# A change to a kernel

A Trainium2 kernel in Tile. Each change is traced through the code before it is run; then its result is given, and at the end why.

## The inputs

From the reference program:

~~~python
D_MODEL = 2048
BATCH = 1
SEQ = 512
DEPTH = 1
HEAD_DIM = 128
N_HEADS = D_MODEL // HEAD_DIM
N_FOX_HEADS = N_HEADS // 2
N_NSA_HEADS = N_HEADS - N_FOX_HEADS
NSA_GROUP = 4
NSA_KV_HEADS = N_NSA_HEADS // NSA_GROUP
D_MIX = (N_FOX_HEADS + N_NSA_HEADS) * HEAD_DIM
CMP_BLOCK = 32
CMP_STRIDE = 16
SLC_BLOCK = 64
SLC_TOPK = 16
WINDOW = 512
Q_BLOCK = 128
D_FF = -(-8 * D_MODEL // (3 * 256)) * 256
RMS_EPS = 1e-6
NEG_INF = -1e30
FORCE_SCORE = 1e9
FOX_W = N_FOX_HEADS * HEAD_DIM
NSA_W = N_NSA_HEADS * HEAD_DIM
KV_W = NSA_KV_HEADS * HEAD_DIM
IN_SPLITS = (FOX_W, FOX_W, FOX_W, N_FOX_HEADS, NSA_W, KV_W, KV_W, KV_W, KV_W, KV_W, KV_W, 3 * N_NSA_HEADS)
IN_WIDTH = sum(IN_SPLITS)
kernel_name = "hybrid_fox_nsa_parallel_heads"
_drawn_inputs = setup_inputs
def setup_inputs(seed: int = 0) -> dict:
    key = jax.random.key(seed)
    ks = jax.random.split(key, 20)
    f32 = jnp.float32
    nrm = lambda k, shape, s: jax.random.normal(k, shape, f32) * s
    gain = lambda k, shape: 1.0 + 0.02 * jax.random.normal(k, shape, f32)
    L = DEPTH
    return {
        "x": nrm(ks[0], (BATCH, SEQ, D_MODEL), 1.0),
        "attn_norm": gain(ks[1], (L, D_MODEL)),
        "w_in": nrm(ks[2], (L, D_MODEL, IN_WIDTH), D_MODEL ** -0.5),
        "fox_forget_bias": 3.0 + 0.5 * jax.random.normal(ks[3], (L, N_FOX_HEADS), f32),
        "fox_q_norm": gain(ks[4], (L, HEAD_DIM)),
        "fox_k_norm": gain(ks[5], (L, HEAD_DIM)),
        "nsa_q_norm": gain(ks[6], (L, HEAD_DIM)),
        "cmp_k_norm": gain(ks[7], (L, HEAD_DIM)),
        "slc_k_norm": gain(ks[8], (L, HEAD_DIM)),
        "win_k_norm": gain(ks[9], (L, HEAD_DIM)),
        "cmp_pos_k": nrm(ks[10], (L, CMP_BLOCK, HEAD_DIM), 0.02),
        "cmp_pos_v": nrm(ks[11], (L, CMP_BLOCK, HEAD_DIM), 0.02),
        "cmp_w_k": nrm(ks[12], (L, CMP_BLOCK, HEAD_DIM, HEAD_DIM), (CMP_BLOCK * HEAD_DIM) ** -0.5),
        "cmp_w_v": nrm(ks[13], (L, CMP_BLOCK, HEAD_DIM, HEAD_DIM), (CMP_BLOCK * HEAD_DIM) ** -0.5),
        "w_out": nrm(ks[14], (L, D_MIX, D_MODEL), D_MIX ** -0.5),
        "ffn_norm": gain(ks[15], (L, D_MODEL)),
        "w_gate": nrm(ks[16], (L, D_MODEL, D_FF), D_MODEL ** -0.5),
        "w_up": nrm(ks[17], (L, D_MODEL, D_FF), D_MODEL ** -0.5),
        "w_down": nrm(ks[18], (L, D_FF, D_MODEL), D_FF ** -0.5),
    }
def setup_inputs(seed=0):
    import zlib
    import numpy as np
    out = dict(_drawn_inputs(seed))
    spreads = {}
    factors = {'attn_norm': 4.775,
     'fox_q_norm': 8.0,
     'fox_k_norm': 8.0,
     'nsa_q_norm': 8.0,
     'cmp_k_norm': 8.0,
     'slc_k_norm': 8.0,
     'win_k_norm': 8.0,
     'cmp_pos_k': 31.684,
     'cmp_pos_v': 25.34,
     'ffn_norm': 3.953}
    for name, (base, spread) in spreads.items():
        noise = np.random.default_rng([zlib.crc32(name.encode()), seed]).standard_normal(out[name].shape)
        drawn = base * np.exp(spread * noise) if base else spread * noise
        out[name] = __import__('jax').numpy.asarray(drawn.astype(out[name].dtype))
    for name, factor in factors.items():
        out[name] = (out[name] * factor).astype(out[name].dtype)
    return out
~~~

## The kernel

This version passes the check below. Parts that the changes do not touch are left out, as marked.

~~~python
from contextlib import ExitStack
import concourse.bass as bass
import concourse.tile as tile
from concourse import mybir
from concourse._compat import with_exitstack
from concourse.masks import make_identity
F32 = mybir.dt.float32
FR = mybir.dt.float32r
AF = mybir.ActivationFunctionType
OP = mybir.AluOpType
AX = mybir.AxisListType
PSUM = bass.MemoryType.PSUM
PACE = mybir.DependencyInfo(mybir.DependencyClass.Sync, mybir.DependencyReason.DATA)
P = 128
D = 2048
T = 512
NK = D // P
HD = 128
NH = 8
NB = T // P
DFF = 5632
NF = DFF // P
NJ = NF // 2
NG = 4
HALF = 8
SCALE = HD ** -0.5
EPS = 1e-6
BIG = 1e30
FAR = 1e33
V_FQ, V_FK, V_NQ, V_CK, V_SK, V_WK = range(6)
V_AN = 6
V_FN = V_AN + NK
V_PK = V_FN + NK
V_PV = V_PK + 32
V_N = V_PV + 32
POFF = (0, 128, 384, 768)
TOFF = (0, 512, 1024, 896)
PROD = ((1, 2, 0, 0), (6, 1, 1, 0), (0, 0, 2, 0), (5, 5, 0, 1), (3, 4, 1, 1), (4, 3, 2, 1), (2, 6, 3, 0))
FORM = 2 * 7 * 256
OFF_BIG = (0,) * 16
OFF_FORM = 48
SHIFT = 8
SKEW = 48
UW = 4 * T + 64
KT = T + 32
FIN = 7
WSLOT = 2 * HALF * P + P
DOWN1 = ((2, 2, 0, 0), (0, 0, 0, 1), (1, 3, 1, 0), (3, 1, 1, 1))
DOWN2 = ((2, 2, 1, 0), (0, 1, 0, 0), (1, 0, 0, 1))
UNITS = 2 * NJ
NOX = 8
WARM = 8
@with_exitstack
def hybrid_layer(ctx: ExitStack, tc: tile.TileContext, xT, vec, ffb, wfirst, wgate, win, cmpw, wout, wgu, wdn, out):
    nc = tc.nc
    pinned = [False]
    def pin(ins):
        return tc.keep_in_program_order(ins) if pinned[0] else ins
    def tt(*args, op):
        return pin(nc.vector.tensor_tensor(*args, op=op))
    def act(*args, **kw):
        return pin(nc.scalar.activation(*args, **kw))
    def load(dst, src):
        return pin(nc.sync.dma_start(dst, src))
    pers = ctx.enter_context(tc.tile_pool(name="pers", bufs=1))
    att = ctx.enter_context(ExitStack())
    ctx.enter_context(tc.tile_pool(name="pad", bufs=1, side="right")).tile([P, 112], F32, name="pad")
    wst_ = ctx.enter_context(ExitStack())
    wpl = wst_.enter_context(tc.tile_pool(name="wpl", bufs=1, side="right"))
    oxp = att.enter_context(tc.tile_pool(name="oxp", bufs=1))
    ap_ = att.enter_context(tc.tile_pool(name="att", bufs=1))
    ps = ctx.enter_context(tc.tile_pool(name="ps", bufs=1, space=PSUM))
    nc.scalar.preload_act_table_set("natural_log_exp_and_others")
    vt = pers.tile([P, V_N], F32, name="vt")
    bigm = pers.tile([P, 16 * 2 * T + 128], FR, name="bigm")
    def big(i):
        at = i * 2 * T + OFF_BIG[i]
        return bigm[:, at:at + 2 * T].rearrange("p (s t) -> p s t", s=2)
    dr = ctx.enter_context(tc.tile_pool(name="dr", bufs=1, space=bass.MemoryType.DRAM))
    wsum = [dr.tile([P, 2, T], F32, name=f"wsum{u}") for u in range(UNITS)]
    def weight_sums():
        for u0 in range(0, UNITS, 2):
            for u in (u0, u0 + 1):
                for i in range(2):
                    yield wsum[u][:, i], wdn[u, :, i * T:(i + 1) * T], {}
            for u in (u0, u0 + 1):
                for i in range(2):
                    yield wsum[u][:, i], wdn[u, :, 3 * T:], {"accum_op": OP.add}
    wsums = weight_sums()
    def sum_weights(after):
        step = next(wsums, None)
        if step is not None:
            d = nc.gpsimd.dma_start(step[0], step[1], **step[2])
            tc.add_manual_dep(d.ins, after.ins.name, PACE)
    def ftile(name):
        return pers.tile([P, T], F32, tag="f", name=name, bufs=4)
    def split(dst, src, scale=None, neg=None):
        if scale is None:
            act(dst[:, 0], src, AF.Copy)
            tt(dst[:, 1], src, dst[:, 0].bitcast(F32), op=OP.subtract)
        else:
            nc.scalar.activation(dst[:, 0], src, AF.Copy, scale=scale)
            nc.vector.scalar_tensor_tensor(dst[:, 1], src, scale, dst[:, 0].bitcast(F32),
                                           op0=OP.mult, op1=OP.subtract)
    def load_w(src, name, skew=0):
        n = src.shape[-1]
        st = wpl.tile([P, HALF * P], F32, tag="ws", name=f"ws_{name}", bufs=3)
        load(st[:, :n], src)
        wp = wpl.tile([P, WSLOT], FR, tag="wp", name=f"wp_{name}", bufs=2)
        wp = wp[:, skew:skew + 2 * HALF * P].rearrange("p (s c) -> p s c", s=2)
        split(wp[:, :, :n], st[:, :n])
        return wp
    def mm3(o, lh, ll, rh, rl, start, stop):
        nc.tensor.matmul(o, lh, rh, start=start, stop=False)
        nc.tensor.matmul(o, lh, rl, start=False, stop=False)
        nc.tensor.matmul(o, ll, rh, start=False, stop=stop)
    def run(steps):
        for _ in steps:
            pass
    def weave(main, sides, at=0):
        done = [0] * len(sides)
        for i, _ in enumerate(main, at + 1):
            for s, (lo, hi, n, gen) in enumerate(sides):
                while done[s] < n and i >= lo + (hi - lo) * done[s] / n:
                    next(gen, None)
                    done[s] += 1
    def gemm_steps(o, srcs, mov, name):
        k = 0
        for j, src in enumerate(srcs):
            wp = load_w(src, f"{name}_{j}")
            for kk in range(src.shape[-1] // P):
                s = slice(kk * P, (kk + 1) * P)
                mm3(o, wp[:, 0, s], wp[:, 1, s], mov[k][:, 0, :], mov[k][:, 1, :],
                    k == 0, k == len(mov) - 1)
                k += 1
                yield
        assert k == len(mov)
    def gemm(*args):
        run(gemm_steps(*args))
    nc.scalar.dma_start(vt, vec)
    def v1(i):
        return vt[:, i:i + 1]
    ident = pers.tile([P, P], F32, name="ident")
    make_identity(nc, ident)
    onesf = ftile("onesf")[:, :P]
    nc.vector.memset(onesf, 1.0)
    ones = pers.tile([P, P], FR, name="ones")
    nc.vector.tensor_copy(ones, onesf)
    def rsqrt(dst, src, n, tmp):
        nc.scalar.activation(dst, src, AF.Ln, scale=1.0 / n, bias=EPS)
        nc.scalar.activation(dst, dst, AF.Exp, scale=-0.5)
        nc.scalar.activation(tmp, dst, AF.Square)
        nc.vector.scalar_tensor_tensor(tmp, src, n * EPS, tmp, op0=OP.add, op1=OP.mult)
        nc.vector.tensor_scalar(tmp, tmp, -0.5 / n, 1.5, op0=OP.mult, op1=OP.add)
        nc.vector.tensor_tensor(dst, dst, tmp, op=OP.mult)
    def colsum(o, src, fr):
        split(fr, src)
        nc.tensor.matmul(o, ones, fr[:, 0], start=True, stop=False)
        nc.tensor.matmul(o, ones, fr[:, 1], start=False, stop=True)
    xg = []
    acc = pers.tile([P, T], F32, name="acc")
    rstd = pers.tile([P, T], F32, name="rstd")
    def row_rstd(name):
        fr = ap_.tile([P, 2, T], FR, tag="fr", name=f"fr_{name}")
        o = ps.tile([P, T], F32, tag="m", name=f"ps_{name}")
        colsum(o, acc, fr)
        rsqrt(rstd, o, float(D), ftile(f"tmp_{name}"))
    dc = ap_.tile([P, NB, 32], F32, name="dc")
    nc.gpsimd.iota(dc, pattern=[[P, NB], [-16, 32]], base=-31, channel_multiplier=1, allow_small_or_imprecise_dtypes=True)
    mc = ap_.tile([P, NB, 32], F32, name="mc")
    nc.vector.tensor_scalar(mc, dc, 0.0, None, op0=OP.is_ge)
    nc.gpsimd.affine_select(dc, dc, pattern=[[P, NB], [-16, 32]], compare_op=OP.is_ge, fill=FAR, base=-31, channel_multiplier=1)
    gneg = ap_.tile([P, 2], F32, name="gneg")
    nc.vector.tensor_scalar_mul(gneg[:, 0:1], v1(V_FQ), -SCALE)
    nc.vector.tensor_scalar_mul(gneg[:, 1:2], v1(V_NQ), -SCALE)
    nproj = [0]
    live = {}
    rT = ap_.tile([P, NB], F32, name="rT")
    e2 = ap_.tile([P, NB], F32, name="e2")
    def token_rstd():
        o = ps.tile([P, T], F32, tag="m", name="ps_rT")
        for i in range(NB):
            nc.tensor.transpose(o[:, i * P:(i + 1) * P], rstd[:, i * P:(i + 1) * P], ident)
        nc.vector.tensor_copy(rT, o[:, ::P])
        nc.vector.tensor_tensor(e2, rT, rT, op=OP.mult)
        nc.vector.reciprocal(e2, e2)
        nc.vector.tensor_scalar_mul(e2, e2, HD * EPS)
    def scaled(z, name):
        t = oxp.tile([P, T], F32, tag="ox", name=f"t_{name}", bufs=NOX)
        nc.vector.tensor_tensor(t, z, rstd, op=OP.mult)
        return t
    def unit(z, name, src, per, width, n, done):
        groups = len(z)
        for j in range(NK // per):
            wp = load_w(src[j], f"{name}_{j}", SKEW)
            for g in range(groups):
                for kk in range(per):
                    k = j * per + kk
                    w = slice(kk * width, kk * width + n)
                    for b in range(NB // groups):
                        c = slice((g * NB // groups + b) * P, (g * NB // groups + b + 1) * P)
                        o = z[g][:, b]
                        nc.tensor.matmul(o, xg[k][:, 0, c], wp[:, 0, w], start=(k == 0 and b == 0), stop=False,
                                         skip_group_check=True)
                        nc.tensor.matmul(o, xg[k][:, 0, c], wp[:, 1, w], start=False, stop=False, skip_group_check=True)
                        nc.tensor.matmul(o, xg[k][:, 1, c], wp[:, 0, w], start=False, stop=(k == NK - 1),
                                         skip_group_check=True)
                    if groups == 2 or kk % 2:
                        yield
                if j == NK // per - 1:
                    done(g)
    def pair_steps(name, done):
        i = nproj[0]
        nproj[0] += 1
        z = [ps.tile([P, 2, 2 * P], F32, tag="g", name=f"ps_{name}{g}", bufs=2) for g in range(2)]
        yield from unit(z, name, win[i], 4, 2 * P, 2 * P, lambda g: done(g, z[g]))
    def spare(name, dtype=F32):
        return oxp.tile([P, 5 * T], dtype, tag="x5", name=name)
    def spare_unit(name):
        return spare(name, FR)
    def unit_tile(name):
        return ap_.tile([P, UW], FR, tag="u", name=name, bufs=4)
    def normed(na, nb, ga, gb, tile=unit_tile):
        t = ap_.tile([P, NB, 2, P], F32, tag="tk", name=f"t_{na}")
        st = ap_.tile([P, 3, NB, 2], F32, tag="sn", name=f"sn_{na}", bufs=2)
        w, y, v = st[:, 0], st[:, 1], st[:, 2]
        def done(g, z):
            c = slice(2 * g, 2 * g + 2)
            nc.scalar.activation(t[:, c].rearrange("p b a d -> p b (a d)"), z, AF.Copy)
            sq = ftile(f"sq_{na}{g}")
            nc.scalar.activation(sq, z.rearrange("p b c -> p (b c)"), AF.Square)
            nc.vector.tensor_reduce(w[:, c], sq.rearrange("p (b a d) -> p b a d", b=2, a=2), axis=AX.X, op=OP.add)
        yield from pair_steps(na, done)
        def finish():
            nc.vector.tensor_tensor(w, w, e2[:, :, None].to_broadcast([P, NB, 2]), op=OP.add)
            nc.scalar.activation(y, w, AF.Ln, scale=1.0 / HD)
            nc.scalar.activation(y, y, AF.Exp, scale=-0.5)
            nc.vector.scalar_tensor_tensor(v, w, -0.5 / HD, y, op0=OP.mult, op1=OP.mult)
            nc.vector.tensor_tensor(v, v, y, op=OP.mult)
            nc.vector.scalar_tensor_tensor(y, v, 1.5, y, op0=OP.add, op1=OP.mult)
            nc.vector.tensor_tensor(t, t, y[:, :, :, None].to_broadcast([P, NB, 2, P]), op=OP.mult)
            yield
            r = tile(na)
            at = [r[:, a * 2 * T:(a + 1) * 2 * T].rearrange("p (s t) -> p s t", s=2) for a in range(2)]
            if na[:2] == "ks":
                kc = r[:, :2 * KT].rearrange("p (s t) -> p s t", s=2)
                live["kc" + na[2:]], live["kt" + na[2:]] = kc, r
                at = [kc[:, :, 32:], r[:, 2 * KT:].rearrange("p (s t) -> p s t", s=2)]
                if na == "ks1":
                    nc.scalar.activation(kc[:, :, :32], Kc[:, :, 32:].bitcast(F32), AF.Copy)
            for a, (name, gain) in enumerate(((na, ga), (nb, gb))):
                o = ps.tile([P, T], F32, tag="t", name=f"nT_{name}", bufs=2)
                for i in range(NB):
                    nc.tensor.transpose(o[:, i * P:(i + 1) * P], t[:, i, a, :], ident)
                d = at[a]
                split(d, o, gain)
                live[name] = d
                yield
        live["finish"] = finish()
    def stream(units):
        behind = iter(())
        for steps in units:
            for i, _ in enumerate(steps):
                if i in (FIN, FIN + 2):
                    next(behind, None)
                yield
            behind = live.pop("finish", iter(()))
            next(behind, None)
        live["finish"] = behind
    def split_values(r, i, z):
        nc.scalar.activation(r[:, 0, i], z, AF.Copy, scale=rT[:, i:i + 1])
        nc.vector.scalar_tensor_tensor(r[:, 1, i], z, rT[:, i:i + 1], r[:, 0, i].bitcast(F32), op0=OP.mult, op1=OP.subtract)
    def value_tile(na, nb):
        r = unit_tile(na)[:, :4 * T].rearrange("p (s b c) -> p s b c", s=2, b=NB)
        live[na], live[nb] = r[:, :, :, :P], r[:, :, :, P:]
        return r
    def values(na, nb):
        r = []
        def done(g, z):
            if not r:
                r.append(value_tile(na, nb))
            for b in range(2):
                split_values(r[0], 2 * g + b, z[:, b])
        yield from pair_steps(na, done)
    def values_and_gates(na, nb):
        z = [ps.tile([P, 1, 2 * P + 32], F32, tag=tag, name=f"ps_fg{i}", bufs=2) for i, tag in enumerate(("g", "g", "s", "s"))]
        r = []
        def done(i):
            if not r:
                r.append(value_tile(na, nb))
            split_values(r[0], i, z[i][:, 0, :2 * P])
            nc.vector.tensor_scalar_mul(tf[:, i], z[i][:, 0, 2 * P:], rT[:, i:i + 1])
        yield from unit(z, "fg", wgate, 2, 3 * P, 2 * P + 32, done)
    def both_keys(kt, x):
        first = x * KT
        second = 2 * KT + x * T - 32
        a = kt[:, first:first + P + 32]
        return bass.AP(tensor=a.tensor, offset=a.offset, ap=[a.ap[0], [second - first, 2], [1, P + 32]])
    class Branch:
        def __init__(self, name, q, k, v, nbs, gcol):
            self.name, self.q, self.k, self.v, self.nbs, self.gcol = name, q, k, v, nbs, gcol
        def scores(self):
            name, q, k = self.name, self.q, self.k
            self.p = p = ap_.tile([P, 1280], F32, tag="p", name=f"p_{name}", bufs=2)
            st = ap_.tile([P, 3, NB], F32, tag="st", name=f"st_{name}", bufs=4)
            for i in reversed(range(NB)):
# ... lines 307 to 309 left out
                if i == 0 and self.kc is not None:
                    if self.start:
                        live["m"] = ps.tile([P, T], F32, tag="m", name=f"m_{name}")
# ... lines 313 to 317 left out
                elif self.kc is not None and self.start and i < NB - 1:
                    s = ps.tile([P, T], F32, tag="s", name=f"s_{name}{i}", bufs=2)
# ... lines 320 to 322 left out
                elif i == 0:
                    s = ps.tile([P, T], F32, tag="s", name=f"s_{name}{i}", bufs=2)
# ... lines 325 to 330 left out
                else:
                    s = ps.tile([P, T], F32, tag="s", name=f"s_{name}{i}", bufs=2)
# ... lines 333 to 346 left out
        def transposes(self):
            name, p = self.name, self.p
            self.pt = pt = ap_.tile([P, 2, 1280], FR, tag="pt", name=f"pt_{name}")
            for js in ((0,), (1, 3), (2,)):
                b = ps.tile([P, T], F32, tag="t", name=f"pT_{name}{js[0]}", bufs=2)
# ... lines 352 to 360 left out
        def pv(self, o, start, stop):
            v, pt = live[self.v], self.pt
            for n, j in enumerate((0, 1, 3, 2)):
                c = slice(TOFF[j], TOFF[j] + T - j * P)
                mm3(o[:, j * P:], v[:, 0, j], v[:, 1, j], pt[:, 0, c], pt[:, 1, c],
                    start and n == 0, stop and n == NB - 1)
                yield
    oT = {}
    def keep(h, o):
# ... lines 370 to 372 left out
        if h < NH - 3:
            if h == 0:
                live["x5"] = spare("o_fox")
            oT[h] = live["x5"][:, h * T:(h + 1) * T]
        elif h < NH - 1:
            oT[h] = ap_.tile([P, 2 * T], F32, tag=("fr", "tk")[h - NH + 3], name=f"o{h}")[:, :T]
        else:
            oT[h] = oxp.tile([P, T], F32, tag="ox", name=f"o{h}", bufs=NOX)
        nc.scalar.activation(oT[h], o, AF.Copy)
    def windows(which, pos):
        for half in range(2):
            if half == 0:
                xb = (ap_.tile([P, 2 * 1280], FR, tag="pt", name=f"xb_{which}") if which == "kc" else spare_unit(f"xb_{which}"))
# ... lines 386 to 390 left out
            for g in range(2):
                tmp = ftile(f"xt_{which}{half}{g}").rearrange("p (l n) -> p l n", l=16)
                pv = vt[:, pos + 16 * half:pos + 16 * half + 16, None].to_broadcast([P, 16, 32])
                nc.vector.tensor_tensor(tmp, tokens[which][g].rearrange("p (n l) -> p l n", l=16), pv, op=OP.add)
                nc.scalar.activation(at[:, 0, g], tmp, AF.Copy)
                nc.vector.tensor_tensor(at[:, 1, g], tmp, at[:, 0, g].bitcast(F32), op=OP.subtract)
                yield
    def window(which, l):
        at = l % 16 * P + l // 16
        return live[which, l // 16][:, at:at + P]
    def compress(which):
        z = ps.tile([P, 2, P], F32, tag="m", name=f"z_{which}")
        wi = 0 if which == "kc" else 4
        for b in range(8):
            st = oxp.tile([P, T], F32, tag="ox", name=f"ws_{which}{b}", bufs=NOX)
            nc.sync.dma_start(st, cmpw[wi + b // 2, :, b % 2 * T:(b % 2 + 1) * T])
            wp = ap_.tile([P, 2, T], FR, tag="p", name=f"wp_{which}{b}", bufs=2)
            split(wp, st)
# ... lines 409 to 412 left out
        keep_z = ap_.tile([P, NB, 32], F32, tag="ct", name=f"zs_{which}", bufs=2)
# ... lines 414 to 417 left out
        if which == "kc":
            zks = ftile("zks")[:64, :P]
            ss = ap_.tile([64, 4], F32, name="ss")
# ... lines 421 to 424 left out
            zkT = ps.tile([P, 64], F32, tag="t", name="zkT", bufs=2)
            nc.tensor.transpose(zkT, zks, ident[:64, :64])
            split(Kc, zkT, v1(V_CK))
            nc.scalar.activation(live["kc0"][:, :, :32], Kc[:, :, :32].bitcast(F32), AF.Copy)
        else:
            yield
            hl = ap_.tile([P, 2, P], FR, tag="p", name="Vhl", bufs=2)[:64]
            nc.scalar.activation(hl[:, 0], r, AF.Copy)
            nc.vector.tensor_tensor(hl[:, 1], r, hl[:, 0].bitcast(F32), op=OP.subtract)
            yield
            for g in range(2):
# ... lines 436 to 439 left out
    def compressed(h, q, t):
# ... lines 441 to 448 left out
        st = ap_.tile([P, 3, NB], F32, tag="st", name=f"stc{h}", bufs=4)
        nc.vector.tensor_tensor(t[:, NB - 1], t[:, NB - 1], s[:, 32:64], op=OP.add)
        nc.vector.scalar_tensor_tensor(t, dc, slope, t, op0=OP.mult, op1=OP.add)
        nc.vector.tensor_reduce(st[:, 0], t, axis=AX.X, op=OP.min)
        nc.vector.tensor_tensor(t, t, st[:, 0, :, None].to_broadcast([P, NB, 32]), op=OP.subtract)
        nc.scalar.activation(t, t, AF.Exp, scale=-1.0)
        nc.vector.tensor_tensor(t, t, mc, op=OP.mult)
# ... lines 456 to 460 left out
        pc = ap_.tile([P, NB, 3, 32], F32, tag="pc", name=f"pc{h}")
        nc.scalar.activation(pc, t[:, :, None, :].to_broadcast([P, NB, 3, 32]), AF.Copy)
        yield
        b = ps.tile([P, T], F32, tag="t", name=f"pcT{h}", bufs=2)
        for i in range(NB):
            nc.tensor.transpose(b[:96, i * P:(i + 1) * P], pc[:, i].rearrange("p r c -> p (r c)"), ident)
        pt = ap_.tile([P, T], FR, tag="fr", name=f"ptc{h}")
        nc.scalar.activation(pt[:96], b[:96], AF.Copy)
        nc.vector.tensor_tensor(pt[32:64], b[32:64], pt[32:64].bitcast(F32), op=OP.subtract)
        yield
        nc.tensor.matmul(live["o"], Vc[:, g], pt[:96], start=False, stop=False)
        yield
    gate = ap_.tile([P, NB, 24], F32, name="gate")
    tf = ap_.tile([P, NB, 32], F32, name="tf")
    ncq = ap_.tile([P, NB, NH], F32, name="ncq")
    Kc = ap_.tile([P, 2, 64], FR, name="Kc")
    Vc = ap_.tile([96, 2, P], FR, name="Vc")
    cumd = dr.tile([NH, T], F32, name="cumd")
    tokens = {}
    def gates():
        bf = ap_.tile([P, NH], F32, name="bf")
        nc.sync.dma_start(bf, bass.AP(tensor=ffb.tensor, offset=ffb.offset, ap=[[0, P], [1, NH]]))
        nc.scalar.activation(gate, tf[:, :, 8:32], AF.Exp, scale=-1.0)
        nc.vector.tensor_scalar_add(gate, gate, 1.0)
        nc.vector.reciprocal(gate, gate)
        lf = ap_.tile([P, 3, NB, NH], F32, name="lf")
# ... lines 487 to 489 left out
        nc.scalar.activation(lf[:, 1], lf[:, 1], AF.Ln, bias=1.0)
        nc.vector.scalar_tensor_tensor(lf[:, 2], lf[:, 0], 0.0, lf[:, 1], op0=OP.min, op1=OP.subtract)
        lfr = ap_.tile([P, 2, NB, NH], FR, name="lfr")
        split(lfr, lf[:, 2])
        tri = ap_.tile([P, T], FR, tag="fr", name="tri")
        trif = ftile("trif")
        nc.vector.memset(trif, 1.0)
        nc.gpsimd.affine_select(trif, trif, pattern=[[1, T]], compare_op=OP.is_ge, fill=0.0, base=0, channel_multiplier=-1)
        nc.vector.tensor_copy(tri, trif)
        yield
        cu = ps.tile([P, T], F32, tag="m", name="ps_cum")
# ... lines 501 to 506 left out
        nc.vector.tensor_copy(cum[:NH], cu[:NH])
        nc.sync.dma_start(cumd, cum[:NH])
        yield
        tq = ps.tile([P, NB, NH], F32, tag="t", name="ps_cq", bufs=2)
# ... lines 511 to 513 left out
    def slopes(h):
        nb = ap_.tile([P, T], F32, tag="nb", name=f"nb{h}", bufs=2)
        nc.gpsimd.iota(nb, pattern=[[-1, T]], base=384, channel_multiplier=1, allow_small_or_imprecise_dtypes=True)
        nc.gpsimd.tensor_scalar(nb, nb, 2.0 ** -(h + 1), 0.0, op0=OP.mult, op1=OP.add)
        nc.gpsimd.affine_select(nb, nb, pattern=[[-1, T]], compare_op=OP.is_ge, fill=FAR, base=384, channel_multiplier=1)
        live[f"nb{h}"] = nb
    def forget_row(h):
        if h < NH:
            live[f"ck{h}"] = ck = ap_.tile([P, T], F32, tag="ck", name=f"ckb{h}")
            nc.sync.dma_start(ck, cumd[h:h + 1, :].to_broadcast([P, T]))
    def branches(first, last):
        for h in range(first, last):
            if h < NH:
# ... lines 527 to 531 left out
                for b, c in (("s", 1), ("w", 2)):
                    br = Branch(f"{b}{h}", q, live[f"k{b}{g}"], f"v{b}{g}", lambda i: nb[:, T - P * (i + 1):], 3 * h + c)
                    br.head, br.start, br.stop, br.kc, br.kt = NH + h, b == "s", b == "w", live[f"kc{g}"], live[f"kt{g}"]
                    if b == "s":
                        br.ct = ap_.tile([P, NB, 32], F32, tag="ct", name=f"ct{h}", bufs=2)
# ... lines 537 to 540 left out
            else:
# ... lines 542 to 546 left out
                def nbs(i):
                    n = P * (i + 1)
                    nb = ap_.tile([P, T], F32, tag="nb", name=f"nbf{f}{i}", bufs=2)
                    nc.gpsimd.tensor_scalar(nb[:, :n], ck[:, :n], ncq[:, i, f:f + 1], 1.0, op0=OP.add, op1=OP.mult)
                    nc.gpsimd.affine_select(nb[:, n - P:n], nb[:, n - P:n], pattern=[[-1, P]], compare_op=OP.is_ge,
                                            fill=BIG, base=0, channel_multiplier=1)
                    return nb[:, :n]
                br = Branch(f"f{f}", q, k, f"vf{f}", nbs, None)
                br.head, br.start, br.stop, br.side, br.kc = f, True, True, iter(()), None
                br.more = lambda: forget_row(f + 1)
                yield br
    def attend(brs):
        def products(b):
            if b.start:
                live["o"] = ps.tile([P, T], F32, tag="o", name=f"o_{b.name}")
            c = b.pv(live["o"], b.start, b.stop)
            for _ in range(3):
                next(c)
            yield
            run(c)
            if b.start and not b.stop:
                next(b.side)
                return
            keep(b.head, live["o"])
            yield
        last = None
        for b in brs:
            a = b.scores()
            t = last.transposes() if last else iter(())
            for n in range(4):
                next(a)
                next(t, None)
                if n == 0:
                    b.more()
                if n == 3 and not b.start:
                    next(b.side)
                if n != 2 or not b.start:
                    yield
                if n == 3 and b.start and b.head >= NH:
                    next(b.side)
                    yield
            if last:
                yield from products(last)
            last = b
        t = last.transposes()
        next(t)
        next(t)
        yield
        run(t)
        yield
        yield from products(last)
    def chain(*gens):
        for g in gens:
            yield from g
    def nsa_q(h):
        return normed(f"qn{h}", f"qn{h + 1}", gneg[:, 1:2], gneg[:, 1:2], spare_unit if h % 4 == 0 else unit_tile)
    def fox_qk(h):
        return normed(f"qf{h}", f"kf{h}", gneg[:, 0:1], v1(V_FK))
    def fox_v(h):
        return values(f"vf{h}", f"vf{h + 1}")
    def nsa_k(g):
        return normed(f"ks{g}", f"kw{g}", v1(V_SK), v1(V_WK))
    first = [ps.tile([P, T], F32, tag=tag, name=f"ps_first{i}", bufs=2) for i, tag in enumerate("sstt")]
    early = spare("early")
    warm = ps.tile([P, NB, P], F32, tag="g", name="warm", bufs=2)
    for i in range(WARM):
        tc.keep_in_program_order(nc.tensor.matmul(warm, ones, ones[:, None, :].to_broadcast([P, NB, P]), start=True, stop=True))
    def square(k, xs):
        if k == 0:
            tc.keep_in_program_order(nc.scalar.activation(acc, xs, AF.Square))
        else:
            sq = ftile(f"sq{k}")
            nc.scalar.activation(sq, xs, AF.Square)
            nc.vector.tensor_tensor(acc, acc, sq, op=OP.add)
    for k in range(NK):
        xs = oxp.tile([P, T], F32, tag="ox", name=f"x_{k}", bufs=NOX)
        nc.sync.dma_start(xs, xT[k])
        ws = early[:, k % 5 * T:(k % 5 + 1) * T]
        nc.sync.dma_start(ws, wfirst[k])
        t = big(k)
        wp = wpl.tile([P, WSLOT], FR, tag="wp", name=f"w0p_{k}", bufs=2)
        wp = wp[:, :2 * HALF * P].rearrange("p (s c) -> p s c", s=2)
        cs = [slice(j * P, (j + 1) * P) for j in range(4)]
        if k == 0:
            g = v1(V_AN)
            order0 = tc.keep_in_program_order
            order0(nc.scalar.activation(t[:, 0], xs, AF.Copy, scale=g))
            order0(nc.vector.tensor_copy(wp[:, 0, :T], ws))
            order0(nc.vector.tensor_tensor(wp[:, 1, :T], ws, wp[:, 0, :T].bitcast(F32), op=OP.subtract))
            order0(nc.vector.scalar_tensor_tensor(t[:, 1], xs, g, t[:, 0].bitcast(F32), op0=OP.mult, op1=OP.subtract))
            for wl, xl in ((0, 0), (1, 0), (0, 1)):
                for j in range(4):
                    order0(nc.tensor.matmul(first[j], wp[:, wl, cs[j]], t[:, xl], start=not wl + xl, stop=False))
        else:
            split(t, xs, v1(V_AN + k))
            split(wp[:, :, :T], ws)
            for j in range(4):
                mm3(first[j], wp[:, 0, cs[j]], wp[:, 1, cs[j]], t[:, 0], t[:, 1], False, k == NK - 1)
            if k == 1:
                square(0, xg_in)
            square(k, xs)
        xg_in = xs
        xg.append(t)
    k0 = nsa_k(0)
    next(k0)
    row_rstd("r1")
    def unload():
        token_rstd()
        yield
        for j, which in enumerate(("kc", "vc")):
            tokens[which] = []
            for g in range(2):
                tokens[which].append(scaled(first[2 * j + g], f"{which}{g}"))
                yield
    order = list(range(NH, 2 * NH)) + list(range(NH))
    om = []
    def out_split():
        t = big(len(om))
        split(t, oT[order[len(om)]])
        om.append(t)
    def out_splits():
        for _ in range(8):
            out_split()
            yield
    U = 32
    units = [k0, values_and_gates("vs0", "vw0"), nsa_q(0), nsa_q(2), nsa_k(1), nsa_q(4), values("vs1", "vw1"), nsa_q(6),
             fox_qk(0), fox_v(0)]
    for h in range(0, NH - 2, 2):
        units += [fox_qk(h + 1), fox_qk(h + 2), fox_v(h + 2)]
    units.append(fox_qk(NH - 1))
    rest = attend(branches(0, 2 * NH))
    plan = [(2, 30, 9, chain(unload(), windows("kc", V_PK))), (26, 42, 4, windows("vc", V_PV)),
            (34, 62, 36, compress("kc")), (66, 105, 52, chain(gates(), compress("vc")))]
    first_score = 3 * U + FIN + 4
    plan.append((first_score, 10 * U, 8 * 9 + 7 * 2, rest))
    for a, b in ((10.05, 11.25), (11.35, 12.55), (12.6, 14.25), (14.35, 15.55), (15.6, 17.25), (17.35, 18.55), (18.6, 20)):
        plan.append((a * U, b * U, 5, rest))
    plan.append((19 * U + 17, 20 * U, 8, out_splits()))
    weave(stream(units), plan)
    x1steps = {}
    z = [ps.tile([P, T], F32, tag="g", name=f"po{n}", bufs=2) for n in (0, HALF)]
    def first_outs():
        wp = {}
        for m, k0, k1 in ((0, 0, 8), (1, 0, 8), (0, 8, 14), (1, 8, 12), (0, 14, 16), (1, 12, 16)):
            if k0 % HALF == 0:
                n = m * HALF
                wp[m] = load_w(wout[n, k0 // HALF], f"o{n}_{k0 // HALF}")
            for k in range(k0, k1):
                if k == len(om):
                    out_split()
                c = slice(k % HALF * P, (k % HALF + 1) * P)
                mm3(z[m], wp[m][:, 0, c], wp[m][:, 1, c], om[k][:, 0, :], om[k][:, 1, :], k == 0, k == NK - 1)
                yield
    plan = [(7, 10, 2, live.pop("finish")), (9, 27, 12, rest)]
    weave(first_outs(), plan)
    run(rest)
    att.close()
    ffp = ctx.enter_context(tc.tile_pool(name="ffp", bufs=1, reuse_waits="tile"))
    x1d = [dr.tile([P, T], F32, name=f"x1d{n}") for n in range(NK)]
    ad = [dr.tile([P, 7, 256], F32, name=f"ad{j}") for j in range(NJ)]
    forma = ffp.tile([P, 2 * FORM + OFF_FORM], FR, tag="fa", name="forma", bufs=1)
    formx = ffp.tile([P, 2 * FORM], FR, name="formx")
    formy = ffp.tile([P, 2 * FORM], FR, tag="fy", name="formy", bufs=1)
    def cut(m, at, n):
        return m[:, at:at + n]
# ... lines 712 to 715 left out
    def form_sums(raw):
        tt(raw[:, 3:5], raw[:, 7:8].to_broadcast([P, 2, 256]), raw[:, 0:3:2], op=OP.subtract)
        tt(raw[:, 5], raw[:, 4], raw[:, 0], op=OP.subtract)
        tt(raw[:, 6], raw[:, 5], raw[:, 1], op=OP.add)
    def form_parts(pair, raw):
        split(forms[pair].rearrange("p s f t -> p s (f t)"), raw[:, 0:7].rearrange("p f t -> p (f t)"))
    def x1_steps(m):
        pair, second = m // 2, m % 2
        n = pair + HALF * second
        xr = ftile(f"xr{n}")
        load(xr, xT[n])
        t = ftile(f"x1_{n}")
        yield
        tt(t, live["z"], xr, op=OP.add)
        pin(nc.scalar.dma_start(x1d[n], t))
        if not second:
            live["raw"] = ffp.tile([P, 8, 256], F32, tag="r", name=f"raw{pair}", bufs=2)
        raw = live["raw"]
        act(raw[:, 1:3] if second else raw[:, 0:8:7], t.rearrange("p (h t) -> p h t", h=2), AF.Copy, scale=v1(V_FN + n))
        sq = xr
        act(sq, t, AF.Square)
# ... lines 737 to 748 left out
    for m in range(2, NK):
        n = m // 2 + HALF * (m % 2)
        z = ps.tile([P, T], F32, tag="g", name=f"po{n}", bufs=2)
# ... lines 752 to 770 left out
    fpl = ctx.enter_context(tc.tile_pool(name="fpl", bufs=1, side="right", reuse_waits="tile"))
    cb = fpl.tile([P, 4, T], F32, name="cb")
    fpl.tile([P, WSLOT - 4 * T], F32, name="between")
    ca = fpl.tile([P, 4, T], F32, name="ca")
    cc = fpl.tile([P, 2, T], F32, name="cc")
    cslots = [ca[:, 0:2], ca[:, 2:4], cc]
    asum = cb.rearrange("p a t -> p (a t)").rearrange("p (f t) -> p f t", f=8)
    def ctile():
        cslots.append(cslots.pop(0))
        return cslots[-1]
    raws = {}
    ORDER = list(range(2 * NJ * NG))
    ORDER[-2:] = ORDER[:-3:-1]
    def fetch(i):
        if i >= 2 * NJ * NG:
            return
        if i in (1, 4):
            r = (asum if i == 1 else ca.rearrange("p a t -> p (a t)").rearrange("p (f t) -> p f t", f=8))
        else:
            pool, tag, bufs = (fpl, "r0", 1) if i == 0 or i % 3 == 2 else (ffp, "r", 2)
            r = pool.tile([P, 8, 256], F32, tag=tag, name=f"r{i}", bufs=bufs)
        raws[i] = r
        load(r[:, 0:4].rearrange("p f c -> p (f c)"), wgu[i // NG % 2, i // NG // 2, ORDER[i] % NG])
    def sums(i):
        r = raws[i]
        tt(r[:, 4:6], r[:, 1:3], r[:, 0:1].to_broadcast([P, 2, 256]), op=OP.add)
        tt(r[:, 6], r[:, 4], r[:, 2], op=OP.add)
        tt(r[:, 7], r[:, 6], r[:, 3], op=OP.add)
    def part_steps(i):
        r = raws.pop(i)
        n = FORM // 2
        dst = [cut(bigm, FORM * (1 + i % 2) + 128 + at, n) for at in (0, n + (SHIFT if i == 1 or i % 16 == 7 else 0))]
        src = r[:, 1:8].rearrange("p f c -> p (f c)")
        split_w[i] = [x.rearrange("p (f c) -> p f c", f=7) for x in dst]
        h = act(dst[0], src, AF.Copy)
        for _ in range(2 if i % 40 == 20 else 1):
            sum_weights(h)
        yield
        tt(dst[1], src, dst[0].bitcast(F32), op=OP.subtract)
    def parts(i):
        run(part_steps(i))
    def halves(x):
        return x.rearrange("p (h t) -> p h t", h=2)
    def both(x):
        return x[:, None].to_broadcast([P, 2, 256])
    def evict(q, name):
# ... lines 817 to 822 left out
        tt(halves(c[:, 0]), halves(q[0]), both(s1), op=OP.add)
        tt(v, q[2][:, 256:512], u, op=OP.subtract)
        yield
        tt(halves(c[:, 1]), halves(q[1]), both(v), op=OP.add)
        tt(u, u, q[1][:, 256:512], op=OP.subtract)
        yield
        tt(u, q[3][:, 0:256], u, op=OP.add)
    fr2 = big(15)
    def row_rstd2(os):
        tmp = ftile("tmp_r2")
        for h, o in enumerate(os):
            c = slice(h * 256, (h + 1) * 256)
            for hl in range(2):
                nc.tensor.matmul(o, ones, fr2[:, hl, c], start=False, stop=(hl == 1), skip_group_check=True)
            rsqrt(rstd[:, c], o, float(D), tmp[:, c])
    def gate_out(j, q):
        yield from evict(q, f"g{j}")
        g = live[f"g{j}"]
        tt(g, g, rstd[:, None, :].to_broadcast([P, 2, T]), op=OP.mult)
        yield
        act(g, g, AF.Silu)
        yield
    def up_out(j, q):
        yield from evict(q, f"u{j}")
        g, u = live.pop(f"g{j}"), live.pop(f"u{j}")
        tt(asum[:, 0:6:5], u[:, :, 0:256], g[:, :, 0:256], op=OP.mult)
        yield
        tt(asum[:, 1:7:5], u[:, :, 256:512], g[:, :, 256:512], op=OP.mult)
        tt(asum[:, 2:4], asum[:, 0:1].to_broadcast([P, 2, 256]), asum[:, 1:6:4], op=OP.subtract)
        tt(asum[:, 7], asum[:, 3], asum[:, 1], op=OP.subtract)
        tt(asum[:, 4], asum[:, 7], asum[:, 6], op=OP.add)
        yield
        pin(nc.scalar.dma_start(ad[j], asum[:, 1:8]))
    WAT = [(formx, 80)] + [(bigm, i * 32 * P) for i in range(3)]
    AAT = [(formx, 33 * P), (bigm, 96 * P + OFF_FORM), (bigm, 112 * P + OFF_FORM)]
    RING = [(fpl, "r0", 1), (ffp, "r", 2), (ffp, "r", 2)]
    raww, rawa, ahead = {}, {}, {}
    turn = [0, 0]
    def fetch2(dst, src):
        d = nc.sync.dma_start(dst, src)
        tc.keep_in_program_order(d)
        return d
    def t2(j):
        m, at = (live["fa"], j - 8) if 8 <= j < 16 else (live["fy"], j if j < 8 else j - 8)
        return cut(m, at * T, T)
    def pass_of(i):
        return i // (2 * NJ), i // NJ % 2, i % NJ
    def load_w(i):
# ... lines 871 to 874 left out
        else:
            pool, tag, bufs = RING[turn[0] % 3]
            turn[0] += 1
            r = pool.tile([P, 4 * T], F32, tag=tag, name=f"wd{i}", bufs=bufs)
# ... lines 879 to 886 left out
    def load_a(i):
        second, j = pass_of(i)[1:]
        at = (8 + 2 * (turn[1] % 3)) * T
        turn[1] += 1
        rawa[i] = cut(live["fa"], at, (3 if second else 4) * 256)
        d = fetch2(rawa[i], ad[j][:, 4:7] if second else ad[j][:, 0:4])
        if i == 2:
            tc.add_manual_dep(d.ins, live["w0"].ins.name, PACE)
    def split2(dst, src):
        h = act(dst[0], src, AF.Copy)
        tt(dst[1], src, dst[0].bitcast(F32), op=OP.subtract)
        return h
    def keep_t2(i):
        r = raww.pop(i)
        tt(t2(i % NJ), r[:, T:2 * T], r[:, 2 * T:3 * T], op=OP.add)
# ... lines 902 to 921 left out
    SETS = (("s", "s", "t", "o"), ("g", "g", "m", "t"))
    BUFS = {"s": 2, "t": 2, "g": 2, "o": 1, "m": 1}
    LAST = 2 * NJ * NG - 1
# ... lines 925 to 939 left out
    for j in range(NJ):
        for which in range(2):
            q = [ps.tile([P, T], F32, tag=tag, name=f"q{which}{j}_{i}", bufs=BUFS[tag])
                 for i, tag in enumerate(SETS[which])]
            for g in range(NG):
# ... lines 945 to 952 left out
                if i == LAST - 2:
                    live["fa"] = ffp.tile([P, 2 * FORM + OFF_FORM], F32, tag="fa", name="rawm", bufs=1)
# ... lines 955 to 978 left out
                    run(x1s)
                    fetch(5)
                elif i == 2:
                    fetch(6)
                if j == 0 and which == 1 and g == 1:
                    row_rstd2([sets[0][3][:, 256:512], q[3][:, 256:512]])
                next(pending, None)
                if i >= LAST - 1:
                    ahead[i - LAST + 1] = splits(i - LAST + 1)
            sets = [q]
            pending = chain(pending, (up_out if which else gate_out)(j, q))
    live["fy"] = ffp.tile([P, 2 * FORM], F32, tag="fy", name="t2m", bufs=1)
    def banks(name, tags):
        return [ps.tile([P, T], F32, tag=tag, name=f"{name}_{i}", bufs=BUFS[tag]) for i, tag in enumerate(tags)]
    kept = [cb, ca]
    def keep1(q, b):
        act(kept[0][:, q], b[0], AF.Copy)
        tt(halves(kept[1][:, q]), halves(b[1]), both(kept[0][:, q, :256]), op=OP.add)
    def fold_early(q):
        y = [k[:, q] for k in kept]
        tt(halves(y[1]), halves(y[1]), both(y[0][:, 256:]), op=OP.subtract)
        yield
        tt(y[0][:, :256], y[0][:, :256], y[1][:, :256], op=OP.subtract)
        yield
        for i in range(2):
            tt(y[i], y[i], rstd, op=OP.mult)
            pin(nc.gpsimd.dma_start(y[i], x1d[8 + 2 * q + i], accum_op=OP.add))
            yield
    def finish_late(q, b):
        s4, s62 = cc[:, q // 2, q % 2 * 256:(q % 2 + 1) * 256], ftile(f"s62_{q}")
        act(s62, b[0], AF.Copy)
        act(s4, b[1][:, :256], AF.Copy)
        yield
        y = [k[:, q] for k in kept]
        def residual(i):
            pin(nc.gpsimd.dma_start(acc, x1d[2 * q + i]))
        def put(i):
            tt(y[i], y[i], acc, op=OP.add)
            pin(nc.gpsimd.dma_start(out[2 * q + i], y[i]))
        residual(1)
        tt(s4, s4, y[0][:, 256:], op=OP.add)
        tt(halves(y[1]), halves(y[1]), both(s4), op=OP.subtract)
        yield
        tt(y[0][:, :256], y[0][:, :256], y[1][:, :256], op=OP.subtract)
        tt(y[0], y[0], s62, op=OP.add)
        yield
        tt(y[1], y[1], rstd, op=OP.mult)
        put(1)
        residual(0)
        yield
        tt(y[0], y[0], rstd, op=OP.mult)
        yield
        put(0)
        yield
    def finish(q, b):
        y = [k[:, q] for k in kept]
        n = 8 + 2 * q
        t4, t62 = ftile(f"t4_{q}"), ftile(f"t62_{q}")
        tt(halves(t4), both(b[1][:, :256]), halves(rstd), op=OP.mult)
        tt(y[1], y[1], t4, op=OP.subtract)
        fetch2(out[n + 1], y[1])
        tt(y[0][:, :256], y[0][:, :256], t4[:, :256], op=OP.add)
        yield
        tt(t62, b[0], rstd, op=OP.mult)
        if q < 3:
            tt(y[0], y[0], t62, op=OP.add)
            fetch2(out[n], y[0])
        else:
            for to, dma in ((slice(0, 256), nc.sync), (slice(256, T), nc.scalar)):
                tt(y[0][:, to], y[0][:, to], t62[:, to], op=OP.add)
                pin(dma.dma_start(out[n][:, to], y[0][:, to]))
        yield
    TAGS = ("ss", "to", "gg", "mt")
    for ps_ in range(4):
        p, second = ps_ // 2, ps_ % 2
        b = [banks(f"pd{ps_}{i}", t) for i, t in enumerate(TAGS)]
        prods = DOWN2 if second else DOWN1
        ends = []
        extra = chain(load_w(2 * NJ), load_w(2 * NJ + 1)) if ps_ == 1 else iter(())
        def got(j):
            i = ps_ * NJ + j
            if i not in ahead:
                load_a(i)
                run(load_w(i))
                ahead[i] = splits(i)
                if not second:
                    keep_t2(i)
            return j, *ahead.pop(i)
        def block(js, parts, end=None):
            ws = [got(j) for j in js]
            if end and ps_ < 3:
                run(extra)
                nxt = [(ps_ + 1) * NJ + n for n in range(2)]
                for i in nxt:
                    load_a(i)
                    run(load_w(i) if i not in raww else ())
                for i in nxt:
                    ahead[i] = splits(i)
                    if ps_ == 1:
                        keep_t2(i)
            if ps_ == 0 and js[0] == 0:
                for _ in range(3):
                    next(pending)
                for i in range(2):
                    keep_t2(i)
            next(pending, None)
            for qs in parts:
                for j, w, a in ws:
                    for q in qs:
                        for fa, fb, k, h in prods:
                            for xp in range(2):
                                nc.tensor.matmul(b[q][k][:, h * 256:(h + 1) * 256], w[0][:, fb, q * P:(q + 1) * P], a[xp][:, fa],
                                                 start=(j == 0 and h == 0 and xp == 0), stop=False, skip_group_check=True)
                for q in qs:
                    for fa, fb, k, h in prods:
                        for j, w, a in ws:
                            nc.tensor.matmul(b[q][k][:, h * 256:(h + 1) * 256], w[1][:, fb, q * P:(q + 1) * P], a[0][:, fa],
                                             start=False, stop=(j == NJ - 1), skip_group_check=True)
                    if end:
                        end(q)
        def closing(js):
            ws = [got(j) for j in js]
            next(pending, None)
            for q in range(4):
                steps = finish(q, b[q])
                for n, (fa, fb, k, h) in enumerate(prods):
                    o = b[q][k][:, h * 256:(h + 1) * 256]
                    c = slice(q * P, (q + 1) * P)
                    for j, w, a in ws:
                        for xp in range(2):
                            nc.tensor.matmul(o, w[0][:, fb, c], a[xp][:, fa], start=False, stop=False, skip_group_check=True)
                    for j, w, a in ws:
                        nc.tensor.matmul(o, w[1][:, fb, c], a[0][:, fa], start=False, stop=(j == NJ - 1), skip_group_check=True)
                    if n != 1:
                        next(steps, None)
        def last(q):
            if not second:
                keep1(q, b[q])
                if p:
                    ends.append(fold_early(q))
            else:
                ends.append(finish_late(q, b[q]))
                next(ends[-1])
# ... lines 1122 to 1134 left out
def _tiles(w, np):
    k, n = w.shape
    w = w.reshape(2, k // (2 * P), P, n // P, P)
    return np.ascontiguousarray(w.transpose(3, 0, 2, 1, 4)).reshape(n // P, 2, P, -1)
def _blocks(w, np):
    w = w.reshape(2, NG, 2, P, -1, 2, P)
    w = np.stack([w[0, ..., 1, :], w[0, ..., 0, :], w[1, ..., 1, :], w[1, ..., 0, :]])
    return np.ascontiguousarray(w.transpose(4, 1, 3, 0, 2, 5)).reshape(-1, NG, P, 4 * 2 * P)
def kernel(x, attn_norm, w_in, fox_forget_bias, fox_q_norm, fox_k_norm, nsa_q_norm, cmp_k_norm, slc_k_norm,
# ... lines 1144 to 1147 left out
    def f(a):
        return np.asarray(a)[0]
# ... lines 1150 to 1156 left out
    def cols(*names):
        return np.concatenate([wi[:, cut[m] + P * i:cut[m] + P * (i + 1)] for m, i in names], axis=1)
# ... lines 1159 to 1168 left out
    fg = fg.reshape(8, 2, P, 3 * P).transpose(0, 2, 1, 3).reshape(8, P, 6 * P)
    vec = np.concatenate(
        [np.stack([f(a) for a in (fox_q_norm, fox_k_norm, nsa_q_norm, cmp_k_norm, slc_k_norm, win_k_norm)], axis=1),
         f(attn_norm).reshape(NK, P).T, f(ffn_norm).reshape(NK, P).T, f(cmp_pos_k).T, f(cmp_pos_v).T], axis=1)
# ... lines 1173 to 1176 left out
    arrays = {
        "xT": f(x).T.reshape(NK, P, T),
        "vec": vec,
        "ffb": f(fox_forget_bias),
        "wfirst": wi[:, cut["kc"]:cut["kc"] + 4 * P].reshape(NK, P, 4 * P),
        "wgate": fg,
        "win": wpairs,
# ... lines 1184 to 1190 left out
    args = [nc.dram_tensor(n, a.shape, mybir.dt.from_np(a.dtype), kind="ExternalInput").ap()
            for n, a in arrays.items()]
    args.append(nc.dram_tensor("out", (NK, P, T), F32, kind="ExternalOutput").ap())
# ... lines 1194 to 1199 left out
~~~

## The check

Each version is built for the chip and then run in the instruction-level simulator with its race detector on. The run must end, and the outputs must be finite and agree with the reference within bounds. A version can fail by a data race, a semaphore race, a deadlock, NaN or inf, wrong values, a read of memory that it has not written, or a refusal by the build. The simulator fills memory that was never written with NaN and refuses most reads of bytes that still belong to an earlier tile. Tile gives a tile its slot at its first write; tiles of one tag take their slots in the order in which the code first writes them, while other ready work may be reordered; a deadlock over slots is found when the kernel is built.

## Change 1, to the kernel above

~~~diff
--- before.py
+++ after.py
@@ -137,7 +137,11 @@
         assert k == len(mov)
     def gemm(*args):
         run(gemm_steps(*args))
-    nc.scalar.dma_start(vt, vec)
+    x0 = oxp.tile([P, T], F32, tag="ox", name="x_0", bufs=NOX)
+    nc.sync.dma_start(x0, xT[0])
+    early = oxp.tile([P, 5 * T], F32, tag="x5", name="early")
+    nc.scalar.dma_start(early[:, :T], wfirst[0])
+    nc.sync.dma_start(vt, vec)
     def v1(i):
         return vt[:, i:i + 1]
     ident = pers.tile([P, P], F32, name="ident")
@@ -171,8 +175,6 @@
     nc.vector.tensor_scalar(mc, dc, 0.0, None, op0=OP.is_ge)
     nc.gpsimd.affine_select(dc, dc, pattern=[[P, NB], [-16, 32]], compare_op=OP.is_ge, fill=FAR, base=-31, channel_multiplier=1)
     gneg = ap_.tile([P, 2], F32, name="gneg")
-    nc.vector.tensor_scalar_mul(gneg[:, 0:1], v1(V_FQ), -SCALE)
-    nc.vector.tensor_scalar_mul(gneg[:, 1:2], v1(V_NQ), -SCALE)
     nproj = [0]
     live = {}
     rT = ap_.tile([P, NB], F32, name="rT")
@@ -607,7 +609,6 @@
     def nsa_k(g):
         return normed(f"ks{g}", f"kw{g}", v1(V_SK), v1(V_WK))
     first = [ps.tile([P, T], F32, tag=tag, name=f"ps_first{i}", bufs=2) for i, tag in enumerate("sstt")]
-    early = spare("early")
     warm = ps.tile([P, NB, P], F32, tag="g", name="warm", bufs=2)
     for i in range(WARM):
         tc.keep_in_program_order(nc.tensor.matmul(warm, ones, ones[:, None, :].to_broadcast([P, NB, P]), start=True, stop=True))
@@ -619,10 +620,13 @@
             nc.scalar.activation(sq, xs, AF.Square)
             nc.vector.tensor_tensor(acc, acc, sq, op=OP.add)
     for k in range(NK):
-        xs = oxp.tile([P, T], F32, tag="ox", name=f"x_{k}", bufs=NOX)
-        nc.sync.dma_start(xs, xT[k])
         ws = early[:, k % 5 * T:(k % 5 + 1) * T]
-        nc.sync.dma_start(ws, wfirst[k])
+        if k:
+            xs = oxp.tile([P, T], F32, tag="ox", name=f"x_{k}", bufs=NOX)
+            nc.sync.dma_start(xs, xT[k])
+            nc.sync.dma_start(ws, wfirst[k])
+        else:
+            xs = x0
         t = big(k)
         wp = wpl.tile([P, WSLOT], FR, tag="wp", name=f"w0p_{k}", bufs=2)
         wp = wp[:, :2 * HALF * P].rearrange("p (s c) -> p s c", s=2)
@@ -645,6 +649,9 @@
             if k == 1:
                 square(0, xg_in)
             square(k, xs)
+            if k == 1:
+                nc.vector.tensor_scalar_mul(gneg[:, 0:1], v1(V_FQ), -SCALE)
+                nc.vector.tensor_scalar_mul(gneg[:, 1:2], v1(V_NQ), -SCALE)
         xg_in = xs
         xg.append(t)
     k0 = nsa_k(0)
@@ -1035,9 +1042,9 @@
         n = 8 + 2 * q
         t4, t62 = ftile(f"t4_{q}"), ftile(f"t62_{q}")
         tt(halves(t4), both(b[1][:, :256]), halves(rstd), op=OP.mult)
-        tt(y[1], y[1], t4, op=OP.subtract)
+        pin(nc.gpsimd.tensor_tensor(y[1], y[1], t4, op=OP.subtract))
+        tt(y[0][:, :256], y[0][:, :256], t4[:, :256], op=OP.add)
         fetch2(out[n + 1], y[1])
-        tt(y[0][:, :256], y[0][:, :256], t4[:, :256], op=OP.add)
         yield
         tt(t62, b[0], rstd, op=OP.mult)
         if q < 3:
~~~

### Trace

1. Hunks in diff order.
 - H1: `x0` (pool `oxp`, tag `ox`, 8 slots) is created and loaded on the sync queue. `early` (tag `x5`, [P, 2560] F32) is created, and its first 512 columns are loaded from `wfirst[0]` on the scalar queue. The `vt` load moves from scalar to sync.
 - H2: two writes of `gneg` are removed from the prologue.
 - H3: `early = spare("early")` is removed.
 - H4: the loop skips the tile and both loads for k=0 and uses `xs = x0`.
 - H5: the two `gneg` writes return inside the k==1 trip.
 - H6: in `finish`, `y[1] - t4` moves from VectorE to GpSimd under `pin`, and the `y[0]` add now precedes the store of `y[1]`.

2. H1 and H3: are the tiles the same as before, under names still read? `spare` returns `oxp.tile([P, 5 * T], dtype, tag="x5", name=name)` with F32 as default, which is exactly the new line. The name `early` is created once and read in `ws = early[:, k % 5 * T:(k % 5 + 1) * T]`. `oxp` exists above, from `oxp = att.enter_context(tc.tile_pool(name="oxp", bufs=1))`. `x_0` is created once, because the loop's creation now sits under `if k:`. Tags, shapes and `bufs=NOX` are equal, so no pool grows.

3. Shapes of the early loads. `xT` is built by `reshape(NK, P, T)`, so `xT[0]` is [128, 512], matching `x0`. `wfirst` is `reshape(NK, P, 4 * P)`, so `wfirst[0]` is [128, 512], matching `early[:, :T]`. Both are plain F32 copies without cast or accumulate, and the Trainium skill's DMA page lists ACT and SP as issuers of plain copies. Legal.

4. Does the first-write order within tag `ox` survive? First writes run x_0 (prologue), x_1 … x_15 (loop), then `t_kc0` and so on from `scaled`. No other `ox` tile is written between the prologue and k=1. Slots: x_0 to x_7 take the eight slots; x_8 needs one of them released, for example x_0. The readers of x_0 are the k=0 activation, the k=0 `scalar_tensor_tensor`, and `square(0, xg_in)` in trip k=1. All are traced before x_8, and none depends on x_8. No cycle over slots.

5. Column ranges of `early` by hand. k=0 reads columns 0–511, loaded on the scalar queue. k=1 loads 512–1023 on sync; k=4 loads 2048–2559. k=5 loads 0–511 again, on sync. Can that second write overtake the first, now that the queues differ? The k=0 readers `nc.vector.tensor_copy(wp[:, 0, :T], ws)` and the following subtract read those bytes. They wait for the scalar-queue load, and the k=5 load, a write after those reads, waits for them. The chain runs load, reader, load through tracked dependencies, not queue order. Trip k=15 reads 0–511 from the load made at k=15, by the same rule. Closed by the two vector reads standing between the writes.

6. `vt` on the sync queue: does any read of it precede its load? `v1(i)` only makes a view. With the `gneg` writes gone from the prologue, the first printed reader is the k=0 activation with `scale=g`, `g = v1(V_AN)`. It is traced after `nc.sync.dma_start(vt, vec)`, and Tile places a wait on that load. Being second on the sync queue affects time only.

7. Could the scalar-queue load be held by something that needs it? It has no source dependency inside the kernel and its destination slot is fresh, the first `x5` tile. Its neighbour on ScalarE is the table preload, which touches neither `early` nor `wfirst`. Nothing to wait for, so no cycle.

8. H4: at k=0 `xs = x0`, then `xg_in = xs`. At k=1 the `else` arm runs `square(0, xg_in)` with x0, then `square(1, xs)` with x_1. `acc` receives x0 squared, then the sum with x_1 squared. From k=2 the `xs` name is the fresh tile. The same sixteen terms are summed.

9. H2 and H5: is `gneg` written before any reader? The writes are traced inside trip k=1. Readers take `gneg[:, 1:2]` in `nsa_q` and `gneg[:, 0:1]` in `fox_qk`, whose generators are first advanced under `weave(stream(units), plan)`, long after the loop. `k0 = nsa_k(0)` is advanced earlier, but passes `v1(V_SK)` and `v1(V_WK)`. `gneg` is a plain `ap_` tile with its own tag, so a later first write upsets no rotation. Both columns are written with the same `-SCALE` factors. Its vector neighbours in trip 1 are the `acc` add and, in trip 2, the split; they touch other tiles.

10. H6, operands. `y = [k[:, q] for k in kept]` with `kept = [cb, ca]`, both F32 tiles in `fpl`, an SBUF pool. So `y[1]` is `ca[:, q]`, [128, 512] F32. `t4` is an `ftile`, SBUF, also [128, 512] F32. The Trainium skill's GPSIMD page forbids PSUM operands there; the PSUM bank `b[1]` is read only by the preceding `tt(halves(t4), both(b[1][:, :256]), halves(rstd), op=OP.mult)` on VectorE. Both inputs start at partition 0 and share a shape. An elementwise fp32 subtract is ordinary GpSimd work; the result equals the VectorE one within rounding.

11. H6, ordering into the subtract. `t4` is written by VectorE, a cross-engine read that Tile guards. `y[1]` was last updated by `pin(nc.gpsimd.dma_start(y[i], x1d[8 + 2 * q + i], accum_op=OP.add))` in `fold_early`. Issue order on the Pool queue does not prove that DMA landed, so does a wait remain? The overlap is on `ca[:, q]`, tracked by access history, so the subtract waits on the DMA's completion. The lines that advance `ends` are left out, but the old subtract depended on the same advance. The eight Q7 cores each work on their own partitions here, and the preceding Pool item on these bytes is a DMA with its semaphore.

12. H6, ordering out. The `y[0]` add writes `cb[:, q, :256]` and reads `t4` while GpSimd also reads `t4`: two reads, no hazard. `fetch2(out[n + 1], y[1])` follows both and reads `ca[:, q]`, so it waits on the GpSimd write. `y[0]` is disjoint from `y[1]`, so the swapped order changes no value. The second half still finds `y[0]` updated before `t62` is added.

13. Slots of tag `f` (4 buffers): t4_0, t62_0, t4_1, t62_1, then t4_2 may take t4_0's slot. Its release now includes the GpSimd subtract of q=0. That subtract depends on the vector product t4_0 and the accumulate DMA, both earlier in the trace. In the last trip, t4_3 may take t4_1's slot and so wait for t4_1's GpSimd read, likewise earlier. All pinned edges and slot edges point backward in program order, so none closes a loop.

14. Does the shared SBUF port pair matter? The Trainium skill says a DVE op with two SBUF inputs and a GpSimd op that reads SBUF block one another for the instruction. That is a delay, not a fault. The final outputs for q=3 remain: `out[15]` from `y[1]`, `out[14]` in two halves.

15. Weighing. No step left a fault standing. The riskiest new access is the GpSimd update of `ca[:, q]` between an accumulate DMA and a store; it is closed by Tile's tracking of `y[1]` and by the order of `fetch2(out[n + 1], y[1])` after it. The left-out lines that advance `fold_early` carry the small remaining doubt. The forecast is that the version passes.

Verdict before the run: it passes the check (chance of passing: 90 in 100).

### Result

The version passed the check.

## Why change 1 passed

A near version read memory that it had not written, or went out of bounds:

~~~text
RuntimeError: Attempt to read data for sbuf tensor vt_75 (id: 6) accessed memory that's uninitialized
~~~

From that version to this one:

~~~diff
--- before.py
+++ after.py
@@ -138,4 +138,9 @@
     def gemm(*args):
         run(gemm_steps(*args))
+    x0 = oxp.tile([P, T], F32, tag="ox", name="x_0", bufs=NOX)
+    nc.sync.dma_start(x0, xT[0])
+    early = oxp.tile([P, 5 * T], F32, tag="x5", name="early")
+    nc.scalar.dma_start(early[:, :T], wfirst[0])
+    nc.sync.dma_start(vt, vec)
     def v1(i):
         return vt[:, i:i + 1]
@@ -171,6 +176,4 @@
     nc.gpsimd.affine_select(dc, dc, pattern=[[P, NB], [-16, 32]], compare_op=OP.is_ge, fill=FAR, base=-31, channel_multiplier=1)
     gneg = ap_.tile([P, 2], F32, name="gneg")
-    nc.vector.tensor_scalar_mul(gneg[:, 0:1], v1(V_FQ), -SCALE)
-    nc.vector.tensor_scalar_mul(gneg[:, 1:2], v1(V_NQ), -SCALE)
     nproj = [0]
     live = {}
@@ -607,5 +610,4 @@
         return normed(f"ks{g}", f"kw{g}", v1(V_SK), v1(V_WK))
     first = [ps.tile([P, T], F32, tag=tag, name=f"ps_first{i}", bufs=2) for i, tag in enumerate("sstt")]
-    early = spare("early")
     warm = ps.tile([P, NB, P], F32, tag="g", name="warm", bufs=2)
     for i in range(WARM):
@@ -619,12 +621,11 @@
             nc.vector.tensor_tensor(acc, acc, sq, op=OP.add)
     for k in range(NK):
-        xs = oxp.tile([P, T], F32, tag="ox", name=f"x_{k}", bufs=NOX)
-        nc.sync.dma_start(xs, xT[k])
         ws = early[:, k % 5 * T:(k % 5 + 1) * T]
-        if k == 0:
-            nc.scalar.dma_start(ws, wfirst[k])
-            nc.sync.dma_start(vt, vec)
+        if k:
+            xs = oxp.tile([P, T], F32, tag="ox", name=f"x_{k}", bufs=NOX)
+            nc.sync.dma_start(xs, xT[k])
+            nc.sync.dma_start(ws, wfirst[k])
         else:
-            nc.sync.dma_start(ws, wfirst[k])
+            xs = x0
         t = big(k)
         wp = wpl.tile([P, WSLOT], FR, tag="wp", name=f"w0p_{k}", bufs=2)
@@ -649,4 +650,7 @@
                 square(0, xg_in)
             square(k, xs)
+            if k == 1:
+                nc.vector.tensor_scalar_mul(gneg[:, 0:1], v1(V_FQ), -SCALE)
+                nc.vector.tensor_scalar_mul(gneg[:, 1:2], v1(V_NQ), -SCALE)
         xg_in = xs
         xg.append(t)
~~~

The place most easily broken is `vt`: its load moves to another queue while its early readers move too. The load `nc.sync.dma_start(vt, vec)` stands before `def v1(i)`, so it is traced before every printed read of `vt`. The first printed reader is now the k=0 activation with `scale=g`, where `g = v1(V_AN)`.

The near version shows what this prevents. It issued `nc.sync.dma_start(vt, vec)` only under `if k == 0:` in the loop. The prologue still held `nc.vector.tensor_scalar_mul(gneg[:, 0:1], v1(V_FQ), -SCALE)` and its twin, traced before that load. Its message says `vt_75` "accessed memory that's uninitialized". The message names the tensor but no reader; likely it was that first `gneg` multiply.

The deciding rule comes from the code and the message: dependencies follow the order in which the code traces accesses, so a read traced before its tile's only load gets no wait on it. Here the early load alone suffices for the old `gneg` position; moving the multiplies to k == 1 is further distance (that moving the multiplies alone passes is not run).

The `x0` and `early` loads also precede their readers. The GpSimd subtract in `finish` stands outside the near diff and completed in the passing run.

The trace in hindsight. Step 6 decided it: the `vt` load is traced ahead of its first printed reader, which is exactly what the near version lacked; step 9 adds that `gneg` is written before `nsa_q` and `fox_qk` use it. The recounts hold: columns 0–511 are reloaded at k=5, k=10 and k=15 (step 5 names only the first and the last), and `out[15]`, `out[14]` are right for q=3. Step 11 rested partly on the left-out lines that advance `ends`; in the simulator the pass settles that doubt about the subtract after `fold_early`, and nothing about the chip.

To carry over. When a load of a shared constant tile is moved later or to another queue, find the first read of that tile in traced order, small prologue multiplies included, and check that the load is still traced before it.
